# A change to a kernel

A Trainium2 kernel in Tile. Each change is traced through the code before it is run; then its result is given, and at the end why.

## The inputs

From the reference program:

~~~python
D_MODEL = 1024
BATCH = 1
SEQ = 512
DEPTH = 2
A_HEADS = 8
A_HEAD_DIM = 64
A_V_DIM = 2 * A_HEAD_DIM
A_WIDTH = A_HEADS * A_V_DIM
B_HEADS = 8
B_QK_DIM = 64
B_V_DIM = 128
B_WIDTH = B_HEADS * B_V_DIM
CONV_WIDTH = 4
CHUNK = 64
Q_BLOCK = 128
ROPE_THETA = 10000.0
EPS = 1e-6
NEG_INIT = -1e30
SPLITS = (
    A_HEADS * 2 * A_HEAD_DIM,
    A_HEADS * 2 * A_HEAD_DIM,
    A_WIDTH,
    A_WIDTH,
    2 * B_HEADS * B_QK_DIM,
    B_WIDTH,
    B_HEADS,
    B_HEADS,
    B_WIDTH,
    B_WIDTH,
    D_MODEL,
    D_MODEL,
)
D_IN = sum(SPLITS)
kernel_name = 'hybrid_diffattn_mlstm_gated_block'
_drawn_inputs = setup_inputs
def setup_inputs(seed: int = 0) -> dict:
    key = jax.random.key(seed)
    ks = jax.random.split(key, 16)
    f32 = jnp.float32
    x = jax.random.normal(ks[0], (BATCH, SEQ, D_MODEL), f32)
    offsets = jax.random.randint(ks[1], (BATCH, 1), 0, 4096, dtype=jnp.int32)
    positions = (offsets + jnp.arange(SEQ, dtype=jnp.int32)[None, :]).astype(jnp.int32)
    norm_g = 1.0 + 0.02 * jax.random.normal(ks[2], (DEPTH, D_MODEL), f32)
    w_in = jax.random.normal(ks[3], (DEPTH, D_MODEL, D_IN), f32) * D_MODEL ** -0.5
    q_norm_g = 1.0 + 0.02 * jax.random.normal(ks[4], (DEPTH, A_HEAD_DIM), f32)
    k_norm_g = 1.0 + 0.02 * jax.random.normal(ks[5], (DEPTH, A_HEAD_DIM), f32)
    lambda_qk = 0.1 * jax.random.normal(ks[6], (DEPTH, 4, A_HEAD_DIM), f32)
    attn_norm_g = 1.0 + 0.02 * jax.random.normal(ks[7], (DEPTH, A_V_DIM), f32)
    w_out_a = jax.random.normal(ks[8], (DEPTH, A_WIDTH, D_MODEL), f32) * A_WIDTH ** -0.5
    conv_w = jax.random.normal(ks[9], (DEPTH, CONV_WIDTH, 2 * B_HEADS * B_QK_DIM), f32) * CONV_WIDTH ** -0.5
    conv_b = 0.02 * jax.random.normal(ks[10], (DEPTH, 2 * B_HEADS * B_QK_DIM), f32)
    igate_b = 0.1 * jax.random.normal(ks[11], (DEPTH, B_HEADS), f32)
    fgate_b = jnp.linspace(3.0, 6.0, B_HEADS, dtype=f32)[None, :] + 0.1 * jax.random.normal(ks[12], (DEPTH, B_HEADS), f32)
    mlstm_norm_g = 1.0 + 0.02 * jax.random.normal(ks[13], (DEPTH, B_V_DIM), f32)
    w_out_b = jax.random.normal(ks[14], (DEPTH, B_WIDTH, D_MODEL), f32) * B_WIDTH ** -0.5
    w_o = jax.random.normal(ks[15], (DEPTH, D_MODEL, D_MODEL), f32) * D_MODEL ** -0.5
    return {'x': x, 'positions': positions, 'norm_g': norm_g, 'w_in': w_in, 'q_norm_g': q_norm_g,
            'k_norm_g': k_norm_g, 'lambda_qk': lambda_qk, 'attn_norm_g': attn_norm_g, 'w_out_a': w_out_a,
            'conv_w': conv_w, 'conv_b': conv_b, 'igate_b': igate_b, 'fgate_b': fgate_b,
            'mlstm_norm_g': mlstm_norm_g, 'w_out_b': w_out_b, 'w_o': w_o}
def setup_inputs(seed=0):
    import zlib
    import numpy as np
    out = dict(_drawn_inputs(seed))
    spreads = {}
    factors = {'norm_g': 3.05,
     'q_norm_g': 8.0,
     'k_norm_g': 7.38,
     'attn_norm_g': 8.0,
     'conv_b': 7.973,
     'igate_b': 64.0,
     'mlstm_norm_g': 8.0}
    for name, (base, spread) in spreads.items():
        noise = np.random.default_rng([zlib.crc32(name.encode()), seed]).standard_normal(out[name].shape)
        drawn = base * np.exp(spread * noise) if base else spread * noise
        out[name] = __import__('jax').numpy.asarray(drawn.astype(out[name].dtype))
    for name, factor in factors.items():
        out[name] = (out[name] * factor).astype(out[name].dtype)
    return out
~~~

## The kernel

This version passes the check below. Parts that the changes do not touch are left out, as marked.

~~~python
import heapq
import math
from contextlib import ExitStack
import concourse.bass as bass
import concourse.tile as tile
from concourse import mybir
from concourse._compat import with_exitstack
F32 = mybir.dt.float32
F32R = mybir.dt.float32r
I32 = mybir.dt.int32
AF = mybir.ActivationFunctionType
ALU = mybir.AluOpType
AX = mybir.AxisListType
PSUM = bass.MemoryType.PSUM
DRAM = bass.MemoryType.DRAM
P = 128
S = 512
D = 1024
NT = S // P
KT = D // P
EPS = 1e-6
NEG = -1e30
MAGIC = 12582912.0
C_ID, C_MA, C_MD, C_IF, C_SEL = 0, 128, 256, 384, 416
C_N = 424
G_AN, G_MN, G_CW, G_CB, G_FB, G_IB = 0, 1, 2, 34, 42, 43
G_N = 44
B_QK, B_LAM, B_N = 0, 128, 384
TUNE = {
# ... lines 30 to 40 left out
    "a0": 23,
    "ap": 18,
    "a4": 4,
    "ml": (1, 10, 11, 11, 13, 28),
    "ahead": 3,
# ... lines 46 to 52 left out
    "pwait": 0.2,
    "wdiff": 3673.3,
    "wsp": 3,
    "wa": (0, 0, 1, 0),
    "wb": (8, 56, 3, 1),
    "wahead": 4,
    "kact": (0, 2),
# ... lines 60 to 79 left out
def piece_keys():
    keys = []
    for c in range(4):
        keys += [("qk", c, kk) for kk in range(4)]
    for n in ("av", "bv", "wo"):
        for c in range(2):
            keys += [(n, c, kk) for kk in range(4)]
    for n in ("az", "bqk", "bo", "bz", "ga", "gb", "woa", "wob"):
        keys += [(n, m) for m in range(8)]
    return keys
KEYS = piece_keys()
KIDX = {k: i for i, k in enumerate(KEYS)}
class Recorder:
    ACT_SET = {"Exp": (0, 6), "Tanh": (0,), "Ln": (6,), "Sin": (9,)}
    SET_NAME = {0: "exp_and_others", 6: "natural_log_exp_and_others", 9: "trig_and_small"}
    def __init__(self, tc):
        self.tc, self.nc = tc, tc.nc
        self.ops = []
        self.acc = {}
        self.tiles = {}
        self.rings = {}
        self.bank = {}
        self.regions = {}
        self.pe_time = 0.0
    class Engine:
        def __init__(self, rec, name, eng):
            self._r, self._n, self._e = rec, name, eng
        def __getattr__(self, fn):
            def call(*a, **k):
                self._r.add(self._n, self._e, fn, a, k)
            return call
    def engine(self, name, eng):
        return Recorder.Engine(self, name, eng)
    def tile(self, pool, bufs, shape, dt, tag, name):
        t = pool.tile(shape, dt, tag=tag, name=name)
        self.own(t, (id(pool), tag), bufs)
        return t
    def own(self, t, ring, bufs):
        r = self.rings.setdefault(ring, {"all": [], "bufs": bufs})
        r["all"].append(t.tensor.name)
        self.tiles[t.tensor.name] = {"ring": ring, "ops": []}
    def region(self, ap):
        t = ap.tensor
        pat = tuple((st, n) for st, n in ap.ap)
        k = (tuple(t.shape), ap.offset, pat)
        if k not in self.regions:
            free = math.prod(k[0][1:])
            p0, np_ = ap.offset // free, pat[0][1]
            off = [ap.offset % free]
            for st, n in pat[1:]:
                if st in (1, -1) and n > 32:
                    off = [o + st * i for o in off for i in list(range(0, n, 32)) + [n - 1]]
                elif st:
                    off = [o + st * i for o in off for i in range(n)]
            mask = quad = 0
            for o in off:
                mask |= 1 << (o >> 5)
            for q in range(p0 // 32, (p0 + np_ - 1) // 32 + 1):
                quad |= 1 << q
            self.regions[k] = quad, mask
        return (t.name,) + self.regions[k]
    def add(self, eng, e, fn, a, k):
        i = len(self.ops)
# ... lines 143 to 183 left out
        rows = None
# ... lines 185 to 188 left out
    def cost(eng, fn, a, k):
        def cols(ap):
            n = 1
            for x in list(ap.shape)[1:]:
                n *= x
            return n
        def ps(ap):
            return isinstance(ap, bass.AP) and ap.space == PSUM
        n = cols(a[0])
# ... lines 198 to 229 left out
    def rate(o):
        src = o["a"][1]
        if o["k"].get("accum_op") is not None:
            return 150.0
        return 175.0 if src.space != DRAM or src.tensor.name.startswith("rows") else 360.0
    LAT = {("ACT", "DVE"): 131, ("ACT", "PE"): 262, ("ACT", "ACT"): 153, ("DVE", "ACT"): 130, ("DVE", "PE"): 240, ("DVE", "DVE"): 127,
           ("PE", "ACT"): 197, ("PE", "DVE"): 196, ("PE", "PE"): 0}
    def schedule(self):
# ... lines 238 to 277 left out
        free = dict.fromkeys(engs, 0.0)
        rt = [0.0] * n
        end = [0.0] * n
        dma = 0.0
# ... lines 282 to 284 left out
        def admit(i):
            for t in ops[i]["tiles"]:
                if not t["live"]:
                    r = rings[t["ring"]]
                    if not r["free"] or r["next"][-1] != t["name"]:
                        return None
            s = rt[i]
            for t in ops[i]["tiles"]:
                if not t["live"]:
                    s = max(s, min(rings[t["ring"]]["free"])[0])
            return s
        todo = [i for i in range(n) if not left[i]]
        cand = dict.fromkeys(engs)
        while len(order) < n:
# ... lines 299 to 340 left out
            if e in at_rows:
                if o["rows"] != at_rows[e]:
                    s = max(s, free[e] + 115.0)
                at_rows[e] = o["rows"]
            if e == "ACT":
                sets = self.ACT_SET.get(self.func(o))
                if sets and table not in sets:
                    s = max(s, free[e] + 1283.0)
                    table = sets[0]
                    load = table
            free[e] = s + c
            end[i] = s + c
            if o["fn"] == "dma_start":
                size = 4.0
                for x in list(o["a"][0].shape):
                    size *= x
                go = s + c if e == "POOL" else s
                dma = max(dma, go) + size / self.rate(o)
                end[i] = max(dma, go) + 2000.0
            for t in o["tiles"]:
                r = rings[t["ring"]]
                if not t["live"]:
                    t["live"] = True
                    cand = dict.fromkeys(engs)
                    m = min(r["free"])
                    r["free"].remove(m)
                    t["old"] = m[1]
                    r["next"].pop()
                    t["rel"] = 0.0
                t["left"] -= 1
                t["rel"] = max(t["rel"], end[i] + 200.0)
                if not t["left"]:
                    r["free"].append((t["rel"], t["name"]))
                    cand = dict.fromkeys(engs)
            o["load"] = load
# ... lines 376 to 382 left out
        self.end = end
        return [i for _, _, i in order]
    @staticmethod
    def func(o):
        f = [str(x) for x in o["a"] if "ActivationFunctionType" in str(type(x))]
        return f[0].split(".")[-1] if f else "Copy"
    def lat(self, a, b):
        return self.LAT.get((a["eng"], b["eng"]), 130 if a["eng"] != "POOL" else 400)
    def issue(self):
        order = self.schedule()
        self.nc.scalar.preload_act_table_set(self.SET_NAME[6])
        for i in order:
            o = self.ops[i]
            if o["load"] is not None:
                self.tc.keep_in_program_order(self.nc.scalar.preload_act_table_set(self.SET_NAME[o["load"]]))
            self.tc.keep_in_program_order(getattr(o["e"], o["fn"])(*o["a"], **o["k"]))
@with_exitstack
def kernel_body(ctx, tc, x, pos, wp, wg, cst, par, pb, ngb, out):
# ... lines 401 to 403 left out
    class Pool:
        def __init__(self, name, bufs, space=None):
            kw = {} if space is None else {"space": space}
            self.p, self.bufs, self.n = ctx.enter_context(tc.tile_pool(name=name, bufs=bufs, **kw)), bufs, name
        def tile(self, shape, dt, name, tag=None, bufs=None):
            kw = {} if bufs is None else {"bufs": bufs}
            t = self.p.tile(shape, dt, tag=tag or name, name=name, **kw)
            rec.own(t, (self.n, tag or name), bufs or self.bufs)
            return t
# ... lines 413 to 416 left out
    s5 = Pool("s5", 4)
# ... lines 418 to 422 left out
    ps_tr = Pool("ps_tr", 1, PSUM)
    ps_av = Pool("ps_av", 1, PSUM)
    dram = Pool("dram", 1, DRAM)
    V, A, T = rec.engine("DVE", nc.vector), rec.engine("ACT", nc.scalar), rec.engine("PE", nc.tensor)
    SY = rec.engine("SP", nc.sync)
    G = rec.engine("POOL", nc.gpsimd)
    def t2(name, dt=F32):
        return s2.tile([P, S], dt, tag="s2", name=name)
    def t5(shape, name, dt=F32):
        return s5.tile(shape, dt, tag="s5", name=name)
    def small(n, name, dt=F32):
        return sm.tile([P, n], dt, tag=f"sm{n}", name=name)
    def split(hi, lo, src):
        A.copy(hi, src)
        V.tensor_tensor(lo, src, hi.bitcast(F32), ALU.subtract)
    def mm3(dst, ah, al, bh, bl, first, last, **kw):
        T.matmul(dst, ah, bh, start=first, stop=False, **kw)
        T.matmul(dst, ah, bl, start=False, stop=False, **kw)
        T.matmul(dst, al, bh, start=False, stop=last, **kw)
    xcur = big.tile([P, NT, D], F32, tag="big", name="x0")
    xv = x.rearrange("(t p) d -> p t d", p=P)
    ct = cp.tile([P, C_N], F32, name="ct")
    posi = cp.tile([P, NT], I32, name="posi")
    ng0 = qkp.tile([P, D], F32, tag="q2", name="ng0")
    pt = [cp.tile([P, G_N], F32, name=f"par{l}") for l in range(depth)]
    def late_loads():
        SY.dma_start(posi, pos)
        for l in range(depth):
            SY.dma_start(pt[l], par[l])
    ident = ct[:, C_ID : C_ID + P]
    mask_a = ct[:, C_MA : C_MA + P]
    mask_d = ct[:, C_MD : C_MD + P]
    ones = cp.tile([P, P], F32R, name="ones")
    V.memset(ones.bitcast(F32), 1.0)
    epsc = cp.tile([P, 1], F32, name="epsc")
    V.memset(epsc, EPS)
    eps64 = cp.tile([P, 1], F32, name="eps64")
    V.memset(eps64, 64 * EPS)
    lneps = cp.tile([P, 1], F32, name="lneps")
    V.memset(lneps, math.log(EPS))
    zeroc = cp.tile([P, 1], F32, name="zeroc")
    V.memset(zeroc, 0.0)
    rows = dram.tile([16, S], F32, name="rows")
    if TUNE["warm"]:
        pw = ps_acc.tile([P, S], F32, tag="acc", name="warm")
# ... lines 468 to 471 left out
    cosv = cp.tile([P, NT, 32], F32, name="cosv")
    sinv = cp.tile([P, NT, 32], F32, name="sinv")
    def rope_tables():
        NF = NT * 32
        def flat(t):
            return t.rearrange("p a b -> p (a b)")
# ... lines 478 to 480 left out
        for tt in range(NT):
# ... lines 482 to 492 left out
        for _ in range(3):
# ... lines 494 to 510 left out
    def at(t, fn):
        state["n"] += 1
        heapq.heappush(due, (t, state["n"], fn))
    def defer(dt, fn):
        at(state["t"] + dt, fn)
    def run_due():
        fn = heapq.heappop(due)[2]
        if fn() is False:
            at(state["t"] + 1, fn)
    def until(done):
        n = 0
        while not done():
            run_due()
            n += 1
            assert n < 20000
    def room(n):
        return state["q2"] + n <= TUNE["slots"]
    def take(n, keep=lambda: 0):
        until(lambda: room(n + keep()))
        state["q2"] += n
    def give(n):
        state["q2"] -= n
    def q2(name):
        return qkp.tile([P, 2, S], F32R, tag="q2", name=name)
    def q2w(name, dt=F32R):
        return qkp.tile([P, D], dt, tag="q2", name=name)
    def half_zero(name, r):
        t = q2(name)
        G.memset(t[64 * (1 - r) : 64 * (2 - r)].bitcast(F32), 0.0)
        return t
    x1d = dram.tile([S, D], F32, name="x1d")
    def layer_events(l):
        lam_init = 0.8 - 0.6 * math.exp(-0.3 * l)
        par_l = pt[l]
        st = {}
        xres = x if l == 0 else x1d
        last_layer = l == depth - 1
        def layer_consts():
            pbt = t2(f"pb{l}")[:, :B_N]
            SY.dma_start(pbt, pb[l])
            ctab = cp.tile([P, NT, 2, 64], F32, tag="ctab", name=f"ctab{l}")
            stab = cp.tile([P, NT, 2, 64], F32, tag="stab", name=f"stab{l}")
            for i in range(2):
                g = pbt[:, B_QK + 64 * i : B_QK + 64 * i + 64]
                f8 = 8.0 if i else 1.0
                for hf in range(2):
                    gh = g[:, 32 * hf : 32 * hf + 32]
                    go = g[:, 32 * (1 - hf) : 32 * (1 - hf) + 32]
                    V.scalar_tensor_tensor(ctab[:, :, i, 32 * hf : 32 * hf + 32], cosv, f8, gh.unsqueeze(1).to_broadcast([P, NT, 32]), ALU.mult, ALU.mult)
                    V.scalar_tensor_tensor(
                        stab[:, :, i, 32 * hf : 32 * hf + 32], sinv, -f8 if hf == 0 else f8, go.unsqueeze(1).to_broadcast([P, NT, 32]), ALU.mult, ALU.mult
                    )
            st["ctab"], st["stab"] = ctab, stab
            lq = t2(f"lq{l}")[:, :128]
            lamv = pbt[:, B_LAM : B_LAM + 256].rearrange("p (a b d) -> p a b d", a=2, b=2)
            V.tensor_tensor(lq.rearrange("p (a d) -> p a d", a=2), lamv[:, :, 0, :], lamv[:, :, 1, :], ALU.mult)
            ld = small(2, f"ld{l}")
            V.tensor_reduce(ld, lq.rearrange("p (a d) -> p a d", a=2), AX.X, ALU.add)
            A.activation(ld, ld, AF.Exp)
            ml = cp.tile([P, 2], F32, tag=f"ml{l}", name=f"ml{l}")
            V.memset(ml[:, 0:1], 1.0)
# ... lines 572 to 574 left out
            gc = cp.tile([P, 2], F32, tag=f"gc{l}", name=f"gc{l}")
# ... lines 576 to 578 left out
        def norm_in():
            st["hh"] = big.tile([P, KT, S], F32R, tag="hh", name=f"hh{l}")
            st["hl"] = big.tile([P, KT, S], F32R, tag="hl", name=f"hl{l}")
            st["ss"] = cp.tile([P, NT], F32, tag=f"ss{l}", name=f"ss{l}")
            if l == 0:
                st["ng"] = ng0
            else:
                take(1)
                st["ng"] = q2w(f"ng{l}", F32)
                SY.dma_start(st["ng"], ngb[l])
        def norm_stat(tt):
            st[("junk", tt)] = t5([P, D], f"junk{l}_{tt}")
            A.activation(st[("junk", tt)], state["x"][tt], AF.Square, accum_out=st["ss"][:, tt : tt + 1])
        def norm_scale(tt):
            rs = st["ss"][:, tt : tt + 1]
            A.activation(rs, rs, AF.Ln, scale=1.0 / D, bias=epsc)
            A.activation(rs, rs, AF.Exp, scale=-0.5)
            for hf in range(2):
                cs = slice(hf * S, (hf + 1) * S)
                V.scalar_tensor_tensor(st[("junk", tt)][:, cs], state["x"][tt][:, cs], rs, st["ng"][:, cs], ALU.mult, ALU.mult)
            if l:
                give(1)
        def norm_back(tt):
# ... lines 602 to 604 left out
            for hf in range(2):
                pst = (ps_tr if hf == 0 else ps_av).tile([P, 4, P], F32, tag="tr" if hf == 0 else "av", name=f"ht{l}_{tt}_{hf}")
# ... lines 607 to 614 left out
        def tok_piece(key, lhs, done):
            n, c, kk = key
            def run(wh, wl):
                if kk == 0:
                    st[("acc", n, c)] = [ps_acc.tile([P, S], F32, tag="acc", name=f"{n}{l}_{c}_{t}") for t in range(NT)]
# ... lines 620 to 630 left out
        def feat_piece(key, rhs, done):
            n, m = key
            def run(wh, wl):
                acc = ps_acc.tile([P, S], F32, tag="acc", name=f"{n}{l}_{m}")
                wh3 = wh.rearrange("p (k n) -> p k n", k=KT)
                wl3 = wl.rearrange("p (k n) -> p k n", k=KT)
                for k in range(KT):
                    bh, bl = rhs(k)
                    mm3(acc, wh3[:, k, :], wl3[:, k, :], bh, bl, k == 0, k == KT - 1)
                    if k % 2 and k < KT - 1:
                        yield
                done(m, acc)
                yield
            return ("P", key, run)
        def h_tok(k, tt):
            return st["hh"][:, k, tt * P : (tt + 1) * P], st["hl"][:, k, tt * P : (tt + 1) * P]
        def h_all(k):
            return st["hh"][:, k, :], st["hl"][:, k, :]
        def o_all(k):
            until(lambda: st.get("heads") == 8)
            return st["o", k][:, 0, :], st["o", k][:, 1, :]
        CHAIN = {"P1": "X", "P6": "X", "P7": "X", "P4": "X", "P5": "Y", "P3": "Y", "P2": "Z"}
        LEFT = {"P1": "A00", "P2": "A01", "P3": "S4", "P4": "A11", "P5": "S1", "P6": "S2", "P7": "S3"}
        def seven(name, lhs, out, over):
            loc = {}
            seq = TUNE["prods"].split()
            def post(prod, t):
                X, Y, Z = (loc.get(c) for c in "XYZ")
                if prod == "P1":
                    if t == 0:
                        take(1)
                        loc["s1"] = q2w(f"s1_{name}{l}", F32)
                    A.copy(loc["s1"][:, S * t : S * t + S], X[t])
                elif prod == "P5":
# ... lines 665 to 680 left out
            def piece(prod, a):
                def run(wh, wl):
                    c = CHAIN[prod]
                    first = prod in ("P1", "P5", "P2")
                    if first and a == 0:
                        loc[c] = [ps_acc.tile([P, S], F32, tag="acc", name=f"{name}{l}_{prod}_{t}") for t in range(2)]
# ... lines 687 to 699 left out
        def u_half(op, k, t):
            ts = slice(t * P, t * P + P)
            if op == "A00":
                return tuple(x[:, st["ui"][k], ts] for x in st["uA"])
            w, o = {"A01": ("uB", 0), "A11": ("uB", 256), "S4": ("uY", 0), "S1": ("uY", 256), "S3": ("uZ", 0), "S2": ("uZ", 256)}[op]
            i = st["ui"][k]
            return tuple(x[:, i % 2, o + t * P : o + t * P + P] for x in st[w, i // 2])
        def u_over(prod):
            give({"P1": 2, "P3": 4, "P7": 4, "P4": 4}.get(prod, 0))
        def qk_done(c, tt, acc):
            if tt == 0:
                names = ("qs0", "qs1", "ks0", "ks1")
                if c % 2 == 0:
                    until(lambda: c == 0 or st.get(("A", 1), 0) > 5)
                    xt = big.tile([P, 8, S], F32R, tag="big", name=f"qk{l}_{c}x")
# ... lines 715 to 720 left out
                st[("rq", c)] = cp.tile([P, NT, 8], F32, tag=f"rq{c % 2}", name=f"rq{l}_{c}")
# ... lines 722 to 725 left out
            if tt in TUNE["qsq"]:
                for i in range(8):
                    A.activation(sq[:, 64 * i : 64 * i + 64], acc[:, 64 * i : 64 * i + 64], AF.Square, accum_out=ss[:, i : i + 1])
            else:
                A.activation(sq, acc, AF.Square)
                V.tensor_reduce(ss, sq.rearrange("p (g d) -> p g d", d=64), AX.X, ALU.add)
            rq = t2(f"rot{l}_{c}_{tt}")
            r2 = sq
            a4 = acc.rearrange("p (i g d) -> p i g d", i=2, g=4)
            q4 = rq.rearrange("p (i g d) -> p i g d", i=2, g=4)
            s4 = r2.rearrange("p (i g d) -> p i g d", i=2, g=4)
            ctab, stab = st["ctab"], st["stab"]
            V.tensor_tensor(q4, a4, ctab[:, tt].unsqueeze(2).to_broadcast([P, 2, 4, 64]), ALU.mult)
            for hf in range(2):
                o = 32 * hf
                V.tensor_tensor(
                    s4[:, :, :, o : o + 32],
                    a4[:, :, :, 32 - o : 64 - o],
                    stab[:, tt, :, o : o + 32].unsqueeze(2).to_broadcast([P, 2, 4, 32]),
                    ALU.mult,
                )
            V.tensor_tensor(rq, rq, r2, ALU.add)
            st[("rot", tt % 2)] = rq
            if tt % 2 == 0:
                return
            both = st["qss"]
            rqv = st[("rq", c)][:, tt - 1 : tt + 1, :].rearrange("p a b -> p (a b)")
            y = small(16, f"qy{l}_{c}_{tt}")
            A.activation(y, both, AF.Ln, bias=eps64)
            A.activation(y, y, AF.Exp, scale=-0.5)
            t = small(16, f"qt{l}_{c}_{tt}")
            V.tensor_tensor(t, y, y, ALU.mult)
# ... lines 758 to 760 left out
            for t in (tt - 1, tt):
                qk_back(c, t, st[("rot", t % 2)])
        def qk_back(c, tt, rq):
            k3 = rq[:, 256:512].rearrange("p (g d) -> p g d", d=64)
            rk = st[("rq", c)][:, tt, 4:8].unsqueeze(2).to_broadcast([P, 4, 64])
            if tt in TUNE["kact"]:
                for g in range(4):
                    A.activation(k3[:, g, :], k3[:, g, :], AF.Copy, scale=st[("rq", c)][:, tt, 4 + g : 5 + g])
            else:
                V.tensor_tensor(k3, k3, rk, ALU.mult)
            def back():
                pst = ps_tr.tile([P, 4, P], F32, tag="tr", name=f"qkt{l}_{c}_{tt}")
                for g in range(4):
                    T.transpose(pst[:, g, :], rq[:, g * P : (g + 1) * P], ident)
                ts = slice(tt * P, (tt + 1) * P)
                q0, q1, k0, k1 = (t[:, :, ts] for t in st[("qs", c)])
                kl0, kl1 = (t[:, :, ts] for t in st[("kl", c)])
                L, H = slice(0, 64), slice(64, 128)
                for q, k, kl, a, b in ((q0, k0, kl0, L, H), (q1, k1, kl1, H, L)):
                    A.copy(q[a], pst[a, 0:2, :])
                    V.tensor_tensor(q[b], pst[a, 0:2, :], q[a].bitcast(F32), ALU.subtract)
                    A.copy(k[a], pst[a, 2:4, :])
                    A.copy(k[b], pst[a, 2:4, :])
                    V.tensor_tensor(kl[a], pst[a, 2:4, :], k[a].bitcast(F32), ALU.subtract)
                st[("qkn", c)] = tt + 1
            defer(TUNE["qkt"], back)
        def v_done(tag):
            def f(c, tt, acc):
                take(1)
                v = q2(f"{tag}{l}_{c}_{tt}")
                st[(tag, c, tt)] = v
                split(v[:, 0, :], v[:, 1, :], acc)
            return f
        def silu2(dst, acc, name):
            t = t2(name)
            A.activation(t, acc, AF.Tanh, scale=0.5)
            V.scalar_tensor_tensor(dst, t, 1.0, acc, ALU.add, ALU.mult)
        def az_done(m, acc):
            if m > 1:
                until(lambda: st.get(("A", m - 2), 0) > 9)
            g = gp.tile([P, S], F32, tag="gate", name=f"saz{l}_{m}")
            silu2(g, acc, f"taz{l}_{m}")
            st[("az", m)] = g
        def bo_done(m, acc):
            until(lambda: st.get(("A", 6 + m), 0) > 9 if m < 2 else st.get(("M", m - 2), 0) > 5)
            g = gp.tile([P, S], F32, tag="gate", name=f"sbo{l}_{m}")
            A.activation(g, acc, AF.Tanh, scale=0.5)
            st[("bg", m)] = g
        def bz_done(m, acc):
            z = t2(f"sbz{l}_{m}")
            silu2(z, acc, f"tbz{l}_{m}")
            g = st[("bg", m)]
            V.scalar_tensor_tensor(g, g, 1.0, z, ALU.add, ALU.mult)
            st[("bgd", m)] = True
        def ga_done(m, acc):
            if "ua" not in st:
                until(lambda: st.get(("A", 5), 0) > 5)
                st["ua"] = big.tile([P, 8, S], F32, tag="big", name=f"ua{l}")
            A.activation(st["ua"][:, m, :], acc, AF.Tanh, scale=0.5)
            st[("ua", m)] = st["ua"][:, m, :]
        def woa_done(m, acc):
            st["nwoa"] = st.get("nwoa", 0) + 1
            if st["nwoa"] == 8:
                give(8)
            ua = st[("ua", m)]
            V.scalar_tensor_tensor(ua, ua, 1.0, acc, ALU.add, ALU.mult)
        def gb_done(m, acc):
            if m < 2:
                until(lambda: st.get(("M", 6 + m), 0) > 5)
            g = gp.tile([P, S], F32, tag="gate", name=f"sgb{l}_{m}")
            A.activation(g, acc, AF.Tanh, scale=0.5)
            st[("gb", m)] = g
        def wob_done(m, acc):
            n = st["nu"] = st.get("nu", -1) + 1
            g, u = st[("gb", m)], st["ua"][:, m, :]
            V.scalar_tensor_tensor(g, g, 1.0, acc, ALU.add, ALU.mult)
            V.tensor_tensor(u, g, u, ALU.add)
            st["ud", m] = True
            if st.get(("ud", (m + 4) % 8)):
                st.setdefault("up", []).append(m % 4)
            if n == 7:
                give(8)
            while len(st.get("up", [])) > len(st.get("ui", {})) and (n == 7 or len(st.get("ui", {})) < 2):
                u_forms(st["up"][len(st.setdefault("ui", {}))])
        def u_forms(k):
# ... lines 846 to 854 left out
            L, H = slice(0, 256), slice(256, S)
# ... lines 856 to 887 left out
        def bqk_done(m, acc):
# ... lines 889 to 898 left out
            L, H = slice(0, 64), slice(64, 128)
            n = 2 * grp + pl
            def keep():
                return 0 if st.get("nwoa", 0) else 8 - st.get("heads", 0)
# ... lines 903 to 918 left out
        def gate_piece():
            def run(wh, wl):
                acc = ps_acc.tile([P, S], F32, tag="acc", name=f"gt{l}")
                w3 = wh.rearrange("p (k n) -> p k n", k=KT)
                for k in range(KT):
                    bh, bl = h_all(k)
                    T.matmul(acc, w3[:, k, :], bh, start=k == 0, stop=False)
                    T.matmul(acc, w3[:, k, :], bl, start=False, stop=k == KT - 1)
                    if k % 2 and k < KT - 1:
                        yield
                gates(acc)
                yield
            return ("P", "gate", run)
        def gates(acc):
            R = slice(0, 8)
# ... lines 934 to 939 left out
            def logsig():
                pst = ps_tr.tile([P, NT * 8], F32, tag="tr", name=f"gft{l}")
# ... lines 942 to 958 left out
                def rest():
                    lf = ps_tr.tile([P, S], F32, tag="tr", name=f"glf{l}")[R]
# ... lines 961 to 974 left out
                    def back():
                        pst = ps_tr.tile([P, NT, 8], F32, tag="tr", name=f"gct{l}")
                        for i in range(NT):
                            T.transpose(pst[:, i, :], iv[:, i * P : (i + 1) * P], ident[0:8, 0:8])
                        gcol = cp.tile([P, NT, 8], F32, tag="gcol", name=f"gcol{l}")
                        A.copy(gcol, pst)
                        st["gcol"] = gcol
# ... lines 982 to 986 left out
            def step(i):
                def f():
                    prev = st.get((name[0], name[1] - 1), len(fns))
                    if pos[0] != i or not need(i) or (i == 0 and name[1] and prev < TUNE["gate" + name[0]]):
                        return False
                    fns[i]()
                    pos[0] = i + 1
                    st[name] = i + 1
                return f
            for i, dt in enumerate(offs):
                at(t0 + dt, step(i))
        OFF = (0, 512, 1024, 896)
        def attn_head(h, t0):
            c, hl, g = h // 2, h % 2, h // 4
            loc = {}
            def qk(j):
                n = P * (j + 1)
                sc = ps_sc.tile([P, 2, S], F32, tag="sc", name=f"sc{l}_{h}_{j}")
                qs = slice(j * P, (j + 1) * P)
                q, k, kl = st[("qs", c)][0:2], st[("qs", c)][2:4], st[("kl", c)]
                for r in range(2):
                    T.matmul(sc[:, r, :n], q[r][:, hl, qs], k[r][:, hl, :n], start=True, stop=False)
                    T.matmul(sc[:, r, :n], q[r][:, hl, qs], kl[r][:, hl, :n], start=False, stop=True)
                if j == 3 and hl:
                    give(2 if c % 2 == 0 else 6)
                dg = sc[:, :, n - P : n]
                V.tensor_tensor(dg, dg, mask_a.unsqueeze(1).to_broadcast([P, 2, P]), ALU.add)
                mx = small(2, f"mx{l}_{h}_{j}")
                V.tensor_reduce(mx, sc[:, :, :n], AX.X, ALU.max)
                rq = st[("rq", c)][:, j, 2 * hl : 2 * hl + 2]
                V.scalar_tensor_tensor(mx, mx, -1.0, rq, ALU.mult, ALU.mult)
                p = t5([P, 2, S], f"p{l}_{h}_{j}")
                sums = small(2, f"sums{l}_{h}_{j}")
                for r in range(2):
                    A.activation(p[:, r, :n], sc[:, r, :n], AF.Exp, bias=mx[:, r : r + 1], scale=rq[:, r : r + 1], accum_out=sums[:, r : r + 1])
                V.reciprocal(sums, sums)
                V.tensor_tensor(sums, sums, st["ml"], ALU.mult)
                if j in TUNE["actp"]:
                    A.activation(p[:, 1, :n], p[:, 1, :n], AF.Copy, scale=sums[:, 1:2])
                else:
                    V.tensor_scalar(p[:, 1, :n], p[:, 1, :n], sums[:, 1:2], None, ALU.mult)
                V.scalar_tensor_tensor(p[:, 0, :n], p[:, 0, :n], sums[:, 0:1], p[:, 1, :n], ALU.mult, ALU.add)
                loc["p", j] = p
            def tr(j):
                if j == 0:
                    loc["uh"] = t5([P, 1280], f"uh{l}_{h}", F32R)
                    loc["ul"] = t5([P, 1280], f"ul{l}_{h}", F32R)
                pst = ps_tr.tile([P, 4, P], F32, tag="tr", name=f"ut{l}_{h}_{j}")
                for k in range(j + 1):
                    T.transpose(pst[:, k, :], loc["p", j][:, 0, k * P : (k + 1) * P], ident)
                uh, ul = (loc[n].rearrange("p (b c) -> p b c", c=P) for n in ("uh", "ul"))
                bs = slice(j, j + 3 * min(j, 2) + 1, 3)
                split(uh[:, bs, :], ul[:, bs, :], pst[:, : min(j, 2) + 1, :])
                if j == 3:
                    split(uh[:, 7, :], ul[:, 7, :], pst[:, 3, :])
            def av():
                loc["av"] = o = ps_av.tile([P, S], F32, tag="av", name=f"av{l}_{h}")
# ... lines 1044 to 1055 left out
            def fin():
                take(1)
                st["o", h] = q2(f"oa{l}_{h}")
                o = loc["av"]
                r = ms_back(loc["ms"], f"a{l}_{h}", None)
                V.scalar_tensor_tensor(r, o, st["gc"][:, 0:1], r, ALU.mult, ALU.mult)
                V.tensor_tensor(r, r, st[("az", h)], ALU.mult)
                split(st["o", h][:, 0, :], st["o", h][:, 1, :], r)
                st["heads"] = h + 1
            def msq():
                loc["ms"] = ms_front(loc["av"], f"a{l}_{h}", h in TUNE["foldA"])
# ... lines 1067 to 1069 left out
            def need(i):
                if i in (0, 1, 3, 5) and st.get(("qkn", c), 0) < (1, 2, 0, 3, 0, 4)[i]:
                    return False
                if i == 8 and (("av", g, 3) not in st or st.get(("A", h - 1), 10) < 10):
                    return False
                return not (i == 9 and (("az", h) not in st or not room(1)))
            chain(("A", h), t0, o, fns, need)
        def fold(a, name):
            L, H = slice(0, 64), slice(64, 128)
            b = t2(f"fb_{name}")[L]
            yield b
            hl = t2(f"fo_{name}", F32R)
            V.tensor_tensor(a[L], a[L], b, ALU.add)
            A.copy(hl[L], a[L])
            V.tensor_tensor(hl[H], a[L], hl[L].bitcast(F32), ALU.subtract)
            yield [hl]
        def hi_lo(a, name):
            sh, sl = t2(f"msh_{name}", F32R), t2(f"msl_{name}", F32R)
            split(sh, sl, a)
            return [sh, sl]
        def psum_over(dst, parts):
            for i, t in enumerate(parts):
                T.matmul(dst, ones, t, start=i == 0, stop=i == len(parts) - 1)
        def ms_front(o, name, folded):
            sq = t2(f"ms_{name}")
            if not folded:
                A.activation(sq, o, AF.Square)
                return sq, hi_lo(sq, name)
            f = fold(sq, name)
            A.activation(sq[0:64], o[0:64], AF.Square)
            A.activation(next(f), o[64:128], AF.Square)
            return sq, next(f)
        def ms_back(parts, name, add):
            sq, parts = parts
            ms = ps_tr.tile([P, S], F32, tag="tr", name=f"msp_{name}")
            psum_over(ms, parts)
            if add is None:
                A.activation(sq, ms, AF.Ln, scale=1.0 / P, bias=epsc)
            else:
                V.scalar_tensor_tensor(sq, ms, 1.0 / P, add, ALU.mult, ALU.add)
                A.activation(sq, sq, AF.Ln)
            A.activation(sq, sq, AF.Exp, scale=-0.5)
            return sq
        def ml_head(h, t0):
            grp, pl = h // 4, (h % 4) // 2
            loc = {}
            def decay():
                dd = t5([P, 1280], f"dd{l}_{h}")
                for i in range(NT):
                    n = S - P * i
                    SY.dma_start(dd[:, OFF[i] : OFF[i] + n], rows[h : h + 1, P * i :].to_broadcast([P, n]))
                for o in (0, 896):
                    n = 1024 if o == 0 else 256
                    dg = dd[:, o : o + n].rearrange("p (a b) -> p a b", a=2)[:, :, 0:P]
                    V.tensor_tensor(dg, dg, mask_d.unsqueeze(1).to_broadcast([P, 2, P]), ALU.add)
                for i in range(NT):
                    seg = dd[:, OFF[i] : OFF[i] + S - P * i]
                    A.activation(seg, seg, AF.Exp, bias=st["gcol"][:, i, h : h + 1])
                loc["dd"] = dd
            def expm():
                em = t2(f"em{l}_{h}")
                SY.dma_start(em, rows[8 + h : 9 + h, :].to_broadcast([P, S]))
                loc["em"] = em
            def sT(dst, i):
                q, k, ql = st[("mq", h // 2)], st[("mk", h // 2)], st[("mql", grp)]
                ks = slice(P * i, P * (i + 1))
                T.matmul(dst, k[:, h % 2, ks], q[:, h % 2, P * i :], start=True, stop=False)
                T.matmul(dst, k[:, h % 2, ks], ql[h % 2][:, pl, P * i :], start=False, stop=True)
            def scores():
                dd = loc["dd"]
                sc = ps_sc.tile([P, 2, S], F32, tag="sc", name=f"ms{l}_{h}")
                sT(sc[:, 0, :], 0)
                sT(sc[:, 1, 0:384], 1)
                sT(sc[:, 1, 384:512], 3)
                V.scalar_tensor_tensor(dd[:, 0:1024], sc.rearrange("p a b -> p (a b)"), 2.0**-5, dd[:, 0:1024], ALU.mult, ALU.mult)
            def scores2():
                dd = loc["dd"]
                sc = ps_sc.tile([P, 2, S], F32, tag="sc", name=f"ms2{l}_{h}")
# ... lines 1148 to 1157 left out
            def num():
                o = ps_av.tile([P, S], F32, tag="av", name=f"num{l}_{h}")
                loc["num"] = o
                den = ps_tr.tile([P, S], F32, tag="tr", name=f"den{l}_{h}")
# ... lines 1162 to 1188 left out
            def fin():
                take(1)
                st["o", h] = q2(f"ob{l}_{h}")
                o = loc["num"]
                assert ("bgd", h) in st
                r = ms_back(loc["ms"], f"b{l}_{h}", loc["dq"])
                V.scalar_tensor_tensor(r, o, st["gc"][:, 1:2], r, ALU.mult, ALU.mult)
                V.tensor_tensor(r, r, st[("bg", h)], ALU.mult)
                split(st["o", h][:, 0, :], st["o", h][:, 1, :], r)
                st["heads"] = h + 1
            def need(i):
                if i == 0 and "gcol" not in st:
                    return False
                if i == 2 and (("mq", h // 2) not in st or ("mk", h // 2) not in st):
                    return False
                if i == 4 and (("bv", grp, 3) not in st or st.get(("M", h - 1), 6) < 6 or st[("A", 7)] < 10):
                    return False
                if i == 5 and st.get("nwoa", 0) < 8:
                    return False
                return not (i == 5 and (("bgd", h) not in st or not room(1)))
            chain(("M", h), t0, TUNE["ml"], [decay, expm, scores, scores2, num, fin], need)
        def tok(n, c, lhs, done):
            return [tok_piece((n, c, kk), lhs, done) for kk in range(4)]
        def fp(n, m, rhs, done):
            return feat_piece((n, m), rhs, done)
        ps = {}
        for c in range(4):
            ps["qk%d" % c] = tok("qk", c, h_tok, qk_done)
        for c in range(2):
            ps["av%d" % c] = tok("av", c, h_tok, v_done("av"))
            ps["bv%d" % c] = tok("bv", c, h_tok, v_done("bv"))
        ps["wo"] = seven("wo", u_half, wo_out, u_over)
        for n, rhs, done in (("az", h_all, az_done), ("ga", h_all, ga_done), ("gb", h_all, gb_done), ("bo", h_all, bo_done), ("bz", h_all, bz_done),
                             ("bqk", h_all, bqk_done), ("woa", o_all, woa_done), ("wob", o_all, wob_done)):
            for m in range(8):
                ps["%s%d" % (n, m)] = [fp(n, m, rhs, done)]
        ps["gate"] = [gate_piece()]
        out_p = []
        for n in TUNE["order"].split():
            out_p += ps.pop(n)
        assert not ps, ps.keys()
        def norm(tt):
            if tt == 0:
                norm_in()
            norm_stat(tt)
            norm_scale(tt)
            norm_back(tt)
        def begin(t0):
            if l == 0:
                for tt in range(NT):
                    norm(tt)
            if l == 0:
                at(t0 + TUNE["lc"], lambda: (rope_tables(), layer_consts()))
            else:
                at(t0 + TUNE["lc"], layer_consts)
            for h in range(8):
                attn_head(h, t0 + TUNE["a0"] + TUNE["ap"] * h + (TUNE["a4"] if h > 3 else 0))
            for h in range(8):
                ml_head(h, t0 + TUNE["m0"] + TUNE["mp"] * h + (TUNE["m4"] if h > 3 else 0))
# ... lines 1248 to 1257 left out
    def source(l, n, kh, c, a):
        return wp[l, KIDX[n, c, 2 * kh + a]]
# ... lines 1260 to 1274 left out
    def way(i):
        key = pieces[i][1]
        if key == "gate" or key[0] == "seven" and key[2] not in ("P1", "P2", "P3"):
            return "s"
        for w in "ab":
            lo, hi, step, ph = TUNE["w" + w]
            if lo <= i % per < hi and i % step in ((ph,) if isinstance(ph, int) else ph):
                return w
        return "s"
    def wtile(name, dt):
        tag = name.rstrip("0123456789")
        return wpool.tile([P, 1024], dt, tag=tag, bufs=2 if tag == "wr" else 3, name=name)
    def src_of(i):
        l, key = pieces[i]
        if key == "gate":
            return wg[l]
        if key[0] == "seven":
            _, n, prod, a = key
            return source(l, n, *{"P1": (0, 0), "P2": (1, 0), "P3": (1, 1)}[prod], a)
        return wp[l, KIDX[key]]
# ... lines 1295 to 1314 left out
    def load_sums(i):
        if i < len(pieces) and pieces[i][1][0] == "seven" and pieces[i][1][2] in ("P5", "P7") and ("sum", i) not in loaded:
            l, (_, n, prod, a) = pieces[i]
            add_up(l, n, {"P5": "T1", "P7": "T3"}[prod], a)
            loaded["sum", i] = True
# ... lines 1320 to 1374 left out
        for _ in run(*ready[i]):
# ... lines 1376 to 1436 left out
_ORDER = ["x", "pos", "wp", "wg", "cst", "par", "pb", "ngb"]
def kernel(**inputs):
# ... lines 1439 to 1444 left out
    for name in _ORDER:
        a = laid[name]
        arrays[f"in_{name}_dram"] = a
        args.append(nc.dram_tensor(f"in_{name}_dram", a.shape, mybir.dt.from_np(a.dtype), kind="ExternalInput").ap())
    args.append(nc.dram_tensor("out_0_dram", (S, D), F32, kind="ExternalOutput").ap())
# ... lines 1450 to 1454 left out
~~~

## The check

Each version is built for the chip and then run in the instruction-level simulator with its race detector on. The run must end, and the outputs must be finite and agree with the reference within bounds. A version can fail by a data race, a semaphore race, a deadlock, NaN or inf, wrong values, a read of memory that it has not written, or a refusal by the build. The simulator fills memory that was never written with NaN and refuses most reads of bytes that still belong to an earlier tile. Tile gives a tile its slot at its first write; tiles of one tag take their slots in the order in which the code first writes them, while other ready work may be reordered; a deadlock over slots is found when the kernel is built.

## Change 1, to the kernel above

~~~diff
--- before.py
+++ after.py
@@ -53,6 +53,7 @@
     "pwait": 0.2,
     "wdiff": 3673.3,
     "wsp": 3,
+    "qq": 2,
     "wa": (0, 0, 1, 0),
     "wb": (8, 56, 3, 1),
     "wahead": 4,
@@ -356,7 +357,7 @@
                     size *= x
                 go = s + c if e == "POOL" else s
                 dma = max(dma, go) + size / self.rate(o)
-                end[i] = max(dma, go) + 2000.0
+                end[i] = max(dma, go) + (4000.0 if o["a"][1].tensor.name.startswith("rows") else 2500.0)
             for t in o["tiles"]:
                 r = rings[t["ring"]]
                 if not t["live"]:
@@ -439,6 +440,7 @@
         T.matmul(dst, ah, bh, start=first, stop=False, **kw)
         T.matmul(dst, ah, bl, start=False, stop=False, **kw)
         T.matmul(dst, al, bh, start=False, stop=last, **kw)
+    QW, QR = (SY, SY) if TUNE["qq"] == 0 else (G, SY) if TUNE["qq"] == 1 else (G, G)
     xcur = big.tile([P, NT, D], F32, tag="big", name="x0")
     xv = x.rearrange("(t p) d -> p t d", p=P)
     ct = cp.tile([P, C_N], F32, name="ct")
@@ -446,7 +448,8 @@
     ng0 = qkp.tile([P, D], F32, tag="q2", name="ng0")
     pt = [cp.tile([P, G_N], F32, name=f"par{l}") for l in range(depth)]
     def late_loads():
-        SY.dma_start(posi, pos)
+        for c in range(NT):
+            SY.dma_start(posi[32 * c : 32 * c + 32, :], pos.rearrange("(t d) c -> c d t", t=NT)[c])
         for l in range(depth):
             SY.dma_start(pt[l], par[l])
     ident = ct[:, C_ID : C_ID + P]
@@ -552,7 +555,7 @@
             stab = cp.tile([P, NT, 2, 64], F32, tag="stab", name=f"stab{l}")
             for i in range(2):
                 g = pbt[:, B_QK + 64 * i : B_QK + 64 * i + 64]
-                f8 = 8.0 if i else 1.0
+                f8 = 8.0 if i else -1.0
                 for hf in range(2):
                     gh = g[:, 32 * hf : 32 * hf + 32]
                     go = g[:, 32 * (1 - hf) : 32 * (1 - hf) + 32]
@@ -644,6 +647,8 @@
             return ("P", key, run)
         def h_tok(k, tt):
             return st["hh"][:, k, tt * P : (tt + 1) * P], st["hl"][:, k, tt * P : (tt + 1) * P]
+        def h_perm(k, tt):
+            return tuple(st[n][:, k, :].rearrange("p (c t d) -> p t c d", c=NT, t=NT)[:, tt] for n in ("hh", "hl"))
         def h_all(k):
             return st["hh"][:, k, :], st["hl"][:, k, :]
         def o_all(k):
@@ -736,14 +741,9 @@
             s4 = r2.rearrange("p (i g d) -> p i g d", i=2, g=4)
             ctab, stab = st["ctab"], st["stab"]
             V.tensor_tensor(q4, a4, ctab[:, tt].unsqueeze(2).to_broadcast([P, 2, 4, 64]), ALU.mult)
-            for hf in range(2):
-                o = 32 * hf
-                V.tensor_tensor(
-                    s4[:, :, :, o : o + 32],
-                    a4[:, :, :, 32 - o : 64 - o],
-                    stab[:, tt, :, o : o + 32].unsqueeze(2).to_broadcast([P, 2, 4, 32]),
-                    ALU.mult,
-                )
+            a5, s5_ = (x.rearrange("p (i g h d) -> p i g h d", i=2, g=4, h=2) for x in (acc, r2))
+            stb = stab[:, tt].rearrange("p i (h d) -> p i h d", h=2).unsqueeze(2).to_broadcast([P, 2, 4, 2, 32])
+            V.tensor_tensor(s5_, a5[:, :, :, ::-1, :], stb, ALU.mult)
             V.tensor_tensor(rq, rq, r2, ALU.add)
             st[("rot", tt % 2)] = rq
             if tt % 2 == 0:
@@ -761,28 +761,43 @@
             for t in (tt - 1, tt):
                 qk_back(c, t, st[("rot", t % 2)])
         def qk_back(c, tt, rq):
-            k3 = rq[:, 256:512].rearrange("p (g d) -> p g d", d=64)
-            rk = st[("rq", c)][:, tt, 4:8].unsqueeze(2).to_broadcast([P, 4, 64])
+            r8 = rq.rearrange("p (g d) -> p g d", d=64)
             if tt in TUNE["kact"]:
-                for g in range(4):
-                    A.activation(k3[:, g, :], k3[:, g, :], AF.Copy, scale=st[("rq", c)][:, tt, 4 + g : 5 + g])
+                for g in range(8):
+                    A.activation(r8[:, g, :], r8[:, g, :], AF.Copy, scale=st[("rq", c)][:, tt, g : g + 1])
             else:
-                V.tensor_tensor(k3, k3, rk, ALU.mult)
+                V.tensor_tensor(r8, r8, st[("rq", c)][:, tt, 0:8].unsqueeze(2).to_broadcast([P, 8, 64]), ALU.mult)
+            if tt == 0:
+                take(2)
+                st["tr"] = [q2w(f"tr{i}{l}_{c}", F32) for i in range(2)]
+            for i in range(2):
+                V.transpose(st["tr"][i].rearrange("p (a r) -> p a r", r=P)[:, :, 32 * tt : 32 * tt + 32], rq[:, 256 * i : 256 * i + 256])
+            if tt < NT - 1:
+                return
+            scr = dram.tile([S, S], F32, name=f"scr{l}_{c}")
+            for i in range(2):
+                for b in range(NT):
+                    QW.dma_start(
+                        scr[256 * i : 256 * i + 256, P * b : P * b + P].rearrange("(a b) r -> b a r", b=32),
+                        st["tr"][i][32 * b : 32 * b + 32].rearrange("p (a r) -> p a r", r=P),
+                    )
+            give(2)
             def back():
-                pst = ps_tr.tile([P, 4, P], F32, tag="tr", name=f"qkt{l}_{c}_{tt}")
-                for g in range(4):
-                    T.transpose(pst[:, g, :], rq[:, g * P : (g + 1) * P], ident)
-                ts = slice(tt * P, (tt + 1) * P)
-                q0, q1, k0, k1 = (t[:, :, ts] for t in st[("qs", c)])
-                kl0, kl1 = (t[:, :, ts] for t in st[("kl", c)])
                 L, H = slice(0, 64), slice(64, 128)
-                for q, k, kl, a, b in ((q0, k0, kl0, L, H), (q1, k1, kl1, H, L)):
-                    A.copy(q[a], pst[a, 0:2, :])
-                    V.tensor_tensor(q[b], pst[a, 0:2, :], q[a].bitcast(F32), ALU.subtract)
-                    A.copy(k[a], pst[a, 2:4, :])
-                    A.copy(k[b], pst[a, 2:4, :])
-                    V.tensor_tensor(kl[a], pst[a, 2:4, :], k[a].bitcast(F32), ALU.subtract)
-                st[("qkn", c)] = tt + 1
+                s5 = scr.rearrange("(i g e f) t -> i e f g t", i=2, g=2, e=2)
+                (q0, q1, k0, k1), (kl0, kl1) = st[("qs", c)], st[("kl", c)]
+                take(2)
+                for e, q, k, kl, a, b in ((0, q0, k0, kl0, L, H), (1, q1, k1, kl1, H, L)):
+                    r = q2w(f"re{e}{l}_{c}", F32).rearrange("p (g t) -> p g t", g=2)
+                    QR.dma_start(r[a], s5[0, e])
+                    G.dma_start(q[a], s5[0, e])
+                    QR.dma_start(r[b], s5[1, e])
+                    G.dma_start(k[a], s5[1, e])
+                    G.dma_start(k[b], s5[1, e])
+                    V.tensor_tensor(q[b], r[a], q[a].bitcast(F32), ALU.subtract)
+                    V.tensor_tensor(kl[a], r[b], k[b].bitcast(F32), ALU.subtract)
+                give(2)
+                st[("qkn", c)] = NT
             defer(TUNE["qkt"], back)
         def v_done(tag):
             def f(c, tt, acc):
@@ -1010,15 +1025,13 @@
                 if j == 3 and hl:
                     give(2 if c % 2 == 0 else 6)
                 dg = sc[:, :, n - P : n]
-                V.tensor_tensor(dg, dg, mask_a.unsqueeze(1).to_broadcast([P, 2, P]), ALU.add)
+                V.tensor_tensor(dg, dg, mask_a.unsqueeze(1).to_broadcast([P, 2, P]), ALU.subtract)
                 mx = small(2, f"mx{l}_{h}_{j}")
-                V.tensor_reduce(mx, sc[:, :, :n], AX.X, ALU.max)
-                rq = st[("rq", c)][:, j, 2 * hl : 2 * hl + 2]
-                V.scalar_tensor_tensor(mx, mx, -1.0, rq, ALU.mult, ALU.mult)
+                V.tensor_reduce(mx, sc[:, :, :n], AX.X, ALU.min)
                 p = t5([P, 2, S], f"p{l}_{h}_{j}")
                 sums = small(2, f"sums{l}_{h}_{j}")
                 for r in range(2):
-                    A.activation(p[:, r, :n], sc[:, r, :n], AF.Exp, bias=mx[:, r : r + 1], scale=rq[:, r : r + 1], accum_out=sums[:, r : r + 1])
+                    A.activation(p[:, r, :n], sc[:, r, :n], AF.Exp, bias=mx[:, r : r + 1], scale=-1.0, accum_out=sums[:, r : r + 1])
                 V.reciprocal(sums, sums)
                 V.tensor_tensor(sums, sums, st["ml"], ALU.mult)
                 if j in TUNE["actp"]:
@@ -1117,7 +1130,7 @@
                 dd = t5([P, 1280], f"dd{l}_{h}")
                 for i in range(NT):
                     n = S - P * i
-                    SY.dma_start(dd[:, OFF[i] : OFF[i] + n], rows[h : h + 1, P * i :].to_broadcast([P, n]))
+                    G.dma_start(dd[:, OFF[i] : OFF[i] + n], rows[h : h + 1, P * i :].to_broadcast([P, n]))
                 for o in (0, 896):
                     n = 1024 if o == 0 else 256
                     dg = dd[:, o : o + n].rearrange("p (a b) -> p a b", a=2)[:, :, 0:P]
@@ -1128,7 +1141,7 @@
                 loc["dd"] = dd
             def expm():
                 em = t2(f"em{l}_{h}")
-                SY.dma_start(em, rows[8 + h : 9 + h, :].to_broadcast([P, S]))
+                G.dma_start(em, rows[8 + h : 9 + h, :].to_broadcast([P, S]))
                 loc["em"] = em
             def sT(dst, i):
                 q, k, ql = st[("mq", h // 2)], st[("mk", h // 2)], st[("mql", grp)]
@@ -1213,7 +1226,7 @@
             return feat_piece((n, m), rhs, done)
         ps = {}
         for c in range(4):
-            ps["qk%d" % c] = tok("qk", c, h_tok, qk_done)
+            ps["qk%d" % c] = tok("qk", c, h_perm, qk_done)
         for c in range(2):
             ps["av%d" % c] = tok("av", c, h_tok, v_done("av"))
             ps["bv%d" % c] = tok("bv", c, h_tok, v_done("bv"))
~~~

### Trace

1. The diff in order, without judgement.
- TUNE gains `"qq": 2`. The modelled DMA latency becomes 4000 for `rows` sources and 2500 otherwise. `QW, QR` become `(G, G)`.
- `posi` is loaded by four DMAs of [32, 4].
- `f8` for i=0 becomes -1.0. `h_perm` supplies the stationary operand of qk.
- The two half-rotations become one reversed 5-dim `tensor_tensor`.
- `qk_back` scales all 8 groups, uses `V.transpose` into two `tr` tiles (tag q2), and writes DRAM `scr{l}_{c}`. `back` reads it into `re` tiles (tag q2), q and k. The `ps_tr` tiles `qkt` go.
- Attention subtracts the mask, takes the min and uses scale -1.0. The `rows` broadcasts move from SP to POOL.

2. Do permuted rows and positions agree? `h_perm` views 512 tokens as (c t d) = 4, 4, 32. For tt=0, acc row 32c+d holds token 128c+d. For tt=2, row 37 (c=1, d=5) holds 128+64+5 = 197. For tt=3, row 127 holds 384+96+31 = 511. `pos` is [128, 4] with token 128·column + row. `pos.rearrange("(t d) c -> c d t")[1]` gives at d=5, t=2 row 69, column 1, which is token 197. It lands in `posi[37, 2]`. Partition and column both match, and the four DMAs fill all 128 partitions. The sum of squares and `rq` are per row, so they follow the same order.

3. Does the new rotation read the same numbers? `a5[:, :, :, ::-1, :]` has pairs (256,2), (64,4), (-32,2), (1,32). At h=0 it reads columns 32..63, and at h=1 columns 0..31, as the old `32 - o : 64 - o`. `stb` is stab (64,2), 0-step over 4, then (32,2), (1,32).
Could four free dims be illegal? The Trainium skill describes the `s3s3d3_tt` layout as three 3-D patterns. Per operand, acc folds i and g into (64,8), leaving three pairs. `stb` folds h and d into (1,64), leaving three. The output folds to (1,512). Each stream fits when folded on its own. Whether the builder folds is not printed, so some risk of refusal stays. Only acc is in PSUM, so the one-PSUM-input rule holds.

4. The 32×32 transpose. The Trainium skill says the Vector transpose handles independent 32×32 blocks in SBUF. Block (c, a) of `rq` sends row 32c+x, feature 32a+y to `tr[32c+y, 128a+32tt+x]`. Trip tt=0 fills x columns 0..31 of each 128, tt=2 fills 64..95, tt=3 fills 96..127. After four trips all 8·128 = 1024 columns of both tiles are written. Hence `tr[i][32b+y, 128a+r]` is feature 256i+32a+y, token 128b+r. The output is [P, 8, 32] and the input [P, 256], 256 elements each. Acceptance of the differing ranks is not shown.

5. The DRAM write. `scr[256i : 256i+256, 128b : 128b+128].rearrange("(a b) r -> b a r", b=32)` is [32, 8, 128]. The source `tr[i][32b : 32b+32]` has the same shape. For i=1, b=3 this is rows 256..511, columns 384..511. Eight DMAs tile the 512×512 exactly, so nothing unwritten is read afterwards. On the SBUF side only dim 0 steps partitions, as the chip needs.

6. The DRAM read. `"(i g e f) t -> i e f g t"` gives f=64, feature 256i+128g+64e+f. Formerly `pst[a, 0:2]` held q blocks g=0,1 with half e. `s5[0, 0]` into `q0[0:64]` is the same set, [64, 2, 512]. e=1 goes to `q1[64:128]`. k is `s5[1, e]` in both halves. `q[b] = r[a] - q[a]` equals the old residual. `kl[a] = r[b] - k[b]` is the old one read from the other half. Both inputs of each subtraction start in the same quadrant: 0 and 0, or 64 and 64. `r[a]` and `r[b]` are both loaded first.
The F32 to F32R DMAs cast. The skill's DMA page allows casts only from GpSimd, and these are on `G`. The `re` loads have equal dtypes.

7. Ordering through `scr`: a DMA's write and a later DMA's read of the same bytes are not ordered by sharing one queue. `scr` is a tile of the DRAM pool, so writes and reads are tracked with semaphores, provided the recorder issues writes first. Could the recorder reorder them? `region` takes quadrants from `pat[0]` only. A write with i=0 has p0=0, np_=32, hence quad 0. The read `s5[0, 1]` has p0=64 and quads 2, 3. If `add` used this region for DRAM tiles, no edge would join them, and `G.dma_start(q[a], s5[0, 1])` could be issued before the writes. Lines 143 to 183 of `add` are left out, so whether DRAM operands use it is not known. This stays open.

8. q2 slots. `take(2)` comes at tt==0, before the first `tr` write, and `give(2)` after the last recorded read. `back` takes 2 and gives 2 after its last subtraction. `take` runs other due events while rot tiles 0 and 1 wait. Their arguments are fetched from `st`, and no due event calls `qk_done`, so the names stay right. `st["tr"]` is overwritten only at the next c's tt==0, after the last use. The value of `slots` and the s2 depth are not printed, so room cannot be counted. Heads give back 2 or 6 as before, and `qkn = NT` satisfies `need` for 1, 2, 3 and 4.

9. Names: `s5` inside `back` is local, so `t5` still sees the pool. `scr` has one tag per (l, c), eight single uses. `half_zero` tiles keep the zeros of `kl`, as only `kl[a]` is written.

10. Signs. q carries -1 in both ctab and stab, so scores are -s. The old `mx` was -max·rq; q is now scaled by `rq` before scoring, and min(-s) = -max(s) is the bias. `-1.0·(-s) + min` = s - max. If the mask is -1e30 outside the causal part, subtracting gives +1e30, the min ignores it, and exp gives 0. The k scaling by 8 is unchanged. No other printed reader needs unscaled q.

11. The `rows` broadcasts on POOL keep the same bytes and dtype, and the row tile is tracked as before. The latency constants change only the modelled order. The removed `qkt` tiles leave no wait without a partner, because `qkn` is still set.

12. Weighing. Index maps, signs, casts and residuals close. The open points are the hidden DRAM tracking in `add`, the folding of the reversed pattern, and slot room. None is a demonstrated failure. The riskiest new access is the POOL read of `s5[i, e]` after the eight `QW.dma_start` writes; `scr = dram.tile(...)` orders it if the recorder keeps their order. The forecast is a pass, with an early read of `scr` as the leading alternative.

Verdict before the run: it passes the check (chance of passing: 66 in 100).

### Result

The version was refused by the build.

~~~text
AssertionError: matmul: the stationary operand (lhsT) lowers to [[4096, 128], [128, 4], [1, 32]], which must be a [K, M] pattern with exactly one free dimension (got 3 dims including the partition dim); slice or rearrange lhsT so its free dims merge (the compiler back end: "RHS AP can only have one free dimension")
  line 1464, in kernel: kernel_body(tc, *args)
  line 1393, in kernel_body: rec.issue()
  line 399, in issue: self.tc.keep_in_program_order(getattr(o["e"], o["fn"])(*o["a"], **o["k"]))
~~~

## Trying a fix

The message says that a stationary operand may have one free dimension and that this one lowers to [[4096, 128], [128, 4], [1, 32]]. 4096 is KT * S, the row of `hh` or `hl`. [128, 4] and [1, 32] are dims c and d of `h_perm`; four runs of 32 columns, 128 apart, cannot merge. `ps["qk%d" % c]` set it off by passing `h_perm`; step 2 checked its token order, not its legality. The qk rows can be contiguous again, as `h_tok` gives. Then `posi` needs its plain load, and the interleave belongs in the `scr` write, where DMAs can place runs of 32 tokens. A permuted copy of `hh` and `hl` would cost another 32 KiB per partition. A three-dimensional `scr` also mends step 7's doubt, since `region` then gives writes and reads overlapping quadrants and masks.

~~~diff
--- before.py
+++ after.py
@@ -449,6 +449,5 @@
     pt = [cp.tile([P, G_N], F32, name=f"par{l}") for l in range(depth)]
     def late_loads():
-        for c in range(NT):
-            SY.dma_start(posi[32 * c : 32 * c + 32, :], pos.rearrange("(t d) c -> c d t", t=NT)[c])
+        SY.dma_start(posi, pos)
         for l in range(depth):
             SY.dma_start(pt[l], par[l])
@@ -648,6 +647,4 @@
         def h_tok(k, tt):
             return st["hh"][:, k, tt * P : (tt + 1) * P], st["hl"][:, k, tt * P : (tt + 1) * P]
-        def h_perm(k, tt):
-            return tuple(st[n][:, k, :].rearrange("p (c t d) -> p t c d", c=NT, t=NT)[:, tt] for n in ("hh", "hl"))
         def h_all(k):
             return st["hh"][:, k, :], st["hl"][:, k, :]
@@ -772,18 +769,20 @@
                 st["tr"] = [q2w(f"tr{i}{l}_{c}", F32) for i in range(2)]
             for i in range(2):
-                V.transpose(st["tr"][i].rearrange("p (a r) -> p a r", r=P)[:, :, 32 * tt : 32 * tt + 32], rq[:, 256 * i : 256 * i + 256])
+                V.transpose(st["tr"][i][:, 256 * tt : 256 * tt + 256], rq[:, 256 * i : 256 * i + 256])
             if tt < NT - 1:
                 return
-            scr = dram.tile([S, S], F32, name=f"scr{l}_{c}")
+            scr = dram.tile([2, 256, S], F32, name=f"scr{l}_{c}")
             for i in range(2):
                 for b in range(NT):
-                    QW.dma_start(
-                        scr[256 * i : 256 * i + 256, P * b : P * b + P].rearrange("(a b) r -> b a r", b=32),
-                        st["tr"][i][32 * b : 32 * b + 32].rearrange("p (a r) -> p a r", r=P),
-                    )
+                    for t in range(NT):
+                        o = P * t + 32 * b
+                        QW.dma_start(
+                            scr[i, :, o : o + 32].rearrange("(a y) x -> y a x", y=32),
+                            st["tr"][i][32 * b : 32 * b + 32, 256 * t : 256 * t + 256].rearrange("p (a x) -> p a x", x=32),
+                        )
             give(2)
             def back():
                 L, H = slice(0, 64), slice(64, 128)
-                s5 = scr.rearrange("(i g e f) t -> i e f g t", i=2, g=2, e=2)
+                s5 = scr.rearrange("i (g e f) t -> i e f g t", g=2, e=2)
                 (q0, q1, k0, k1), (kl0, kl1) = st[("qs", c)], st[("kl", c)]
                 take(2)
@@ -1227,5 +1226,5 @@
         ps = {}
         for c in range(4):
-            ps["qk%d" % c] = tok("qk", c, h_perm, qk_done)
+            ps["qk%d" % c] = tok("qk", c, h_tok, qk_done)
         for c in range(2):
             ps["av%d" % c] = tok("av", c, h_tok, v_done("av"))
~~~

`h_tok` lowers to one free run of 128. Block (b, a) of trip t lands at `tr[32b+y, 256t+32a+x]` and goes to row 32a+y, column 128t+32b+x of `scr[i]`, so 32 DMAs tile it exactly and each side keeps three dims. The transpose now has plain two-dimensional operands of equal shape. New risk is the DMA count, 32 for 8. The reversed rotation operand, the casts and the slot room have not yet been shown to pass, which weighs most. Chance of passing: 52 in 100.

The patched version passed the check.

The run confirms that the build accepts `h_tok`'s operand and that the outputs agree; the patched version was not run on a chip. The patch cures the refusal. It gives up the permuted qk rows and the four-part `posi` load. DRAM write runs shrink from 128 elements to 32, in 32 DMAs instead of 8 per `scr`. The three-dimensional `scr` and the plain transpose operands were not tested alone, so their need is unproven.

## Why change 1 failed

The deciding rule comes from the message, which quotes the compiler back end: a stationary operand has one free dimension, so a second one is allowed only if it merges. Two dims merge when the outer step equals the inner step times the inner count. Here that product is 1 × 32 = 32, and the outer step was 128, four times that. Before the change, one contiguous token slice protected these lines. The recorder makes the call only when `issue` replays it, and the refusal came there.

On a chip. The build refuses this version, so no program exists and nothing reaches a chip.

The trace in hindsight. Step 2 tested only which token reaches which row. Writing out the operand's steps, as step 3 did for `a5` and `stb`, would have shown the refusal. Step 12's list of open points is incomplete, as it leaves this operand out.

Step 3's doubt about folding fell on lines that the patched version keeps, so the builder accepts them. Step 4's doubt about the ranks is not settled: the patched version gives the transpose two plain two-dimensional operands.

Step 7 rightly found that `region` gives the i=0 writes quad 0 and `s5[0, 1]` quads 2 and 3. The patched version shapes `scr` so that their quads and masks overlap. Whether the left-out lines of `add` would have let the read go early with the old shape stays open, as no run tried it.

To carry over. When a change reorders the columns of a matmul's stationary operand, write out its step and count pairs and check that the free dims merge into one, besides checking which token each column holds.
